# A change to a kernel

A Trainium2 kernel in raw Bass. Each change is traced through the code before it is run; then its result is given, and at the end why.

## The inputs

From the reference program:

~~~python
D_MODEL = 1024
BATCH = 1
SEQ = 256
DEPTH = 2
N_HEADS_A = 8
HEAD_DIM_A = 64
KV_LATENT = 256
IDX_HEADS = 8
IDX_DIM = 64
TOPK_MAX = 256
Q_BLOCK = 128
SSM_D_INNER = 1024
SSM_HEADS = 16
SSM_HEAD_DIM = SSM_D_INNER // SSM_HEADS
SSM_GROUPS = 2
SSM_STATE = 128
SSM_CONV = 4
SSM_CHUNK = 128
SC_WIDTH = D_MODEL
SC_CONV = 3
D_FF = -(-8 * D_MODEL // (3 * 256)) * 256
EPS = 1e-6
A_SIZES = (N_HEADS_A * HEAD_DIM_A, KV_LATENT, IDX_HEADS * IDX_DIM, IDX_DIM, IDX_HEADS)
B_SIZES = (SSM_D_INNER, SSM_D_INNER + 2 * SSM_GROUPS * SSM_STATE, SSM_HEADS)
D_IN_EVEN = sum(A_SIZES) + sum(B_SIZES)
D_OUT_EVEN = N_HEADS_A * HEAD_DIM_A + SSM_D_INNER
DEPTH_2 = 1
NORM_EPS = 1e-6
HG_HEADS = 4
HG_KDIM = 128
HG_VDIM = 128
HG_CHUNK = 64
HG_WIDTH = HG_HEADS * HG_KDIM
ATT_GROUPS = ((128, 1), (512, 4), (2048, 16))
ATT_N_GROUPS = 3
ATT_HEADS_PER_GROUP = 4
ATT_HEAD_DIM = 64
ATT_BLOCK = 128
ATT_WIDTH = ATT_N_GROUPS * ATT_HEADS_PER_GROUP * ATT_HEAD_DIM
PEER_HEADS = 8
def setup_inputs(seed=0):
    out = dict(first_inputs(seed))
    for name, value in second_inputs(seed + 1).items():
        if name != "x":
            out[name + "_2"] = value
    return out
def setup_inputs(seed=0):
    import zlib
    import numpy as np
    out = dict(_drawn_inputs(seed))
    spreads = {}
    factors = {'l0_kv_norm': 4.246,
     'l1_ffn_norm': 2.712,
     'norm1_g_2': 2.761,
     'hg_norm_g_2': 13.186,
     'hg_lb_logits_2': 43.493,
     'q_norm_g_2': 6.319,
     'k_norm_g_2': 25.147,
     'norm2_g_2': 24.288}
    for name, (base, spread) in spreads.items():
        noise = np.random.default_rng([zlib.crc32(name.encode()), seed]).standard_normal(out[name].shape)
        drawn = base * np.exp(spread * noise) if base else spread * noise
        out[name] = __import__('jax').numpy.asarray(drawn.astype(out[name].dtype))
    for name, factor in factors.items():
        out[name] = (out[name] * factor).astype(out[name].dtype)
    return out
~~~

## The kernel

This version passes the check below. Parts that the changes do not touch are left out, as marked.

~~~python
from contextlib import ExitStack
import concourse.bass as bass
import numpy as np
from concourse import mybir
ALU = mybir.AluOpType
ACT = mybir.ActivationFunctionType
AX = mybir.AxisListType
F32 = mybir.dt.float32
F32R = mybir.dt.float32r
U32 = mybir.dt.uint32
P = 128
S = 256
NT = S // P
D = 1024
KC = D // P
# ... lines 16 to 32 left out
PEER_H, PEER_K, NKEYS = 8, 16, 128
GATED = 56
EARLY = NKEYS - GATED
BUILD_ITERS = 2
BUILD_UNITS = GATED // BUILD_ITERS
PICKED = 32
T = S - PICKED
LANES = P // PICKED
FETCH = 3
GROUPS_OF_4 = T // 4
BUILD_GROUPS = GROUPS_OF_4 // BUILD_ITERS
assert BUILD_UNITS == BUILD_GROUPS
# ... lines 45 to 70 left out
class Phase:
    def __init__(self, name, iters, units, first):
        assert iters == 1 or units % SLOTS == 0
        self.name, self.iters, self.units, self.first = name, iters, units, first
# ... lines 75 to 79 left out
def stream_phases():
    out = [("l0_index", 1, 8),
           ("l0_feature", 1, 16),
           ("l0_z", 1, KC),
           ("l0_out", 1, 12)]
    out += pipeline_phases("ffn0", FC, 4, 2)
    out += pipeline_phases("sc", KC, 2, 3)
    out += pipeline_phases("ffn1", FC, 4, 2)
    out += [("l2_token", 1, KC + 2),
            ("l2_mix", 1, 24),
# ... lines 90 to 96 stand in the diff
        phases[name] = Phase(name, iters, units, first)
        first += iters * units
    return phases, first
PHASES, NUNITS = stream_phases()
def loop_turns(n, m, q):
    return len(range(q, n, m))
X_BANKS = (6, 7, 2, 3, 6, 7, 2, 3, 6, 7, 6, 7)
def bank_turns():
# ... lines 105 to 134 left out
    for n, name, chunks in ((1, "ffn0", FC), (2, "sc", KC), (3, "ffn1", FC)):
# ... lines 136 to 161 left out
    out += [(f"early{q}", 4 + q, EARLY // 4) for q in range(4)]
# ... lines 163 to 165 left out
    out += [(f"acc6_{k}", (4, 5, 0, 2, 3, 1, 7, 6)[k], 1) for k in range(8)]
    out += [(f"picked_rows{k}", (4, 0, 5, 2)[k], 1) for k in range(4)]
# ... lines 168 to 171 left out
    used, full, at = [0] * 8, [0] * 8, {}
    for name, bank, iters in bank_turns():
        at[name] = (bank, used[bank], full[bank])
# ... lines 175 to 179 left out
def build(nc, stream, x, vec, row, row2, kv_w, br_w, key_w, u_rows, v_rows, gain_row, spill, out):
# ... lines 181 to 185 left out
    with ctx:
# ... lines 187 to 301 left out
        G = arena[:, 0:NKEYS * T].rearrange("p (i t) -> p i t", t=T)
        copies = arena[:, NKEYS * T:NKEYS * T + D]
        fetched = arena[:, NKEYS * T + D:NKEYS * T + (1 + FETCH) * D].rearrange("p (b f) -> p b f", b=FETCH)
# ... lines 305 to 310 left out
        pick_rms = rows[:, 4 * PICKED:4 * PICKED + 1]
# ... lines 312 to 314 left out
        by_feature = G[:, GATED:GATED + KC, :]
# ... lines 316 to 336 left out
        def ev(name):
            if name not in events:
                events[name] = sem(name)
            return events[name]
        def number(phase, e, i=0, k=1, more=0):
# ... lines 342 to 346 left out
        def turn_of(phase, e, i=0, more=0):
# ... lines 348 to 350 left out
        def unit_in(phase, e, i=0):
# ... lines 352 to 356 left out
        def unit_used(phase, e, i=0):
# ... lines 358 to 360 left out
        def before_turn(name, i=0):
            bank, n, _ = TURNS[name]
            return bank_free[bank], i + n
        def fills(name):
            return bank_full[TURNS[name][0]], 1
        def full(name, i=0):
            bank, _, n = TURNS[name]
            return bank_full[bank], i + (n + 1)
        def frees(name):
            return bank_free[TURNS[name][0]], 1
        def read_out(name, i=0):
            bank, n, _ = TURNS[name]
            return bank_free[bank], i + (n + 1)
        def bank(name):
            return psum[TURNS[name][0]]
# ... lines 376 to 394 left out
        def over_chunks(eng, name, chunks, m, up, body, chain=None, per=0, second=None):
# ... lines 396 to 410 left out
            if second:
                second(f"{name}_tail", PHASES[f"{name}_tail"].units - 1, 0)
# ... lines 413 to 426 left out
        def _(sp):
            for t in range(NT):
                sp.dma_start(X[:, t, :], x[t * P:(t + 1) * P, :]).then_inc(ev("x_loaded"), 16)
            spill_late = []
            def copy_last_tokens():
                sp.wait_ge(ev("h_scaled"), 4)
                sp.dma_start(fetched[:, 0, :], gain_row.partition_broadcast(P)).then_inc(ev("copies_in"), 16)
                for g in range(LANES):
                    lanes = slice(g * PICKED, (g + 1) * PICKED)
                    sp.dma_start(copies[lanes, :], X[last_tokens, 1, :]).then_inc(ev("copies_in"), 16)
                    sp.dma_start(pick_rms[lanes, :], stat[last_tokens, 7:8]).then_inc(ev("copies_in"), 16)
            def spread_picks():
                sp.wait_ge(ev("pick_index"), 1)
                for g in range(LANES):
                    lanes = slice(g * PICKED, (g + 1) * PICKED)
                    sp.dma_start(pick_index[lanes, :], index_u[last_tokens, lanes]).then_inc(ev("pick_index_in"), 16)
                    sp.dma_start(pick_gate[lanes, :], SEL[last_tokens, 1, 2, lanes]).then_inc(ev("pick_gate_in"), 16)
            def spill_one(n):
                sp.wait_ge(*read_out(f"build{n % 3}", n // 3))
                sp.dma_start(spill[n], stage[:, n % STAGED, :]) \
                    .then_inc(ev(f"spilled{n % STAGED}"), 16)
            def back_one(n):
                sp.dma_start(back[:, n % BACK, :], spill[n]).then_inc(ev(f"back{n % BACK}_in"), 16)
            for p in PHASES.values():
                if p.iters == 1:
                    for e in range(p.units):
                        if p.first + e >= SLOTS:
                            sp.wait_ge(split[slot(p.name, e)], turn_of(p.name, e))
                        sp.dma_start(ring[:, slot(p.name, e), :], stream[p.first + e]) \
                            .then_inc(loaded[slot(p.name, e)], 16)
                    if p.name == "l0_index":
                        sp.dma_start(kvw, kv_w).then_inc(ev("kv_w_loaded"), 16)
                elif p.name == "peer_build":
                    for n in range(GATED):
                        i, e = n // BUILD_UNITS, n % BUILD_UNITS
                        sp.wait_ge(split[slot(p.name, e)], turn_of(p.name, e, i))
                        sp.dma_start(ring[:, slot(p.name, e), :], stream[p.first + n]) \
# ... lines 464 to 468 left out
                elif p.name == "peer_rest":
                    for n in range(GATED):
                        i, e = n // 4, n % 4
                        sp.wait_ge(split[slot(p.name, e)], turn_of(p.name, e, i))
                        sp.dma_start(ring[:, slot(p.name, e), :], stream[p.first + n]) \
                            .then_inc(loaded[slot(p.name, e)], 16)
                        if n > SLOTS and n - SLOTS + BACK - 1 < GATED:
                            sp.wait_ge(ev("reweighed"), n - SLOTS)
                            back_one(n - SLOTS + BACK - 1)
                elif p.name == "peer_late":
                    for n in range(EARLY):
                        i, e = n // 4, n % 4
                        sp.wait_ge(split[slot(p.name, e)], turn_of(p.name, e, i))
                        sp.dma_start(ring[:, slot(p.name, e), :], stream[p.first + n]) \
# ... lines 483 to 485 left out
                        if n == EARLY - BACK - 2:
                            for b in range(STAGED):
                                sp.wait_ge(ev(f"spilled{b}"), 16 * loop_turns(GATED, STAGED, b))
                            sp.wait_ge(*full("G3", GROUPS_OF_4 // 4 - 1))
                        if EARLY - BACK - 2 <= n < EARLY - 2:
                            back_one(n - (EARLY - BACK - 2))
                else:
                    with sp.Fori(0, p.iters) as i:
                        for e in range(p.units):
                            sp.wait_ge(split[slot(p.name, e)], turn_of(p.name, e, i))
                            sp.dma_start(ring[:, slot(p.name, e), :],
                                         stream[bass.ds(i * p.units + (p.first + e), 1), :, :]
                                         .rearrange("u p f -> p (u f)")).then_inc(loaded[slot(p.name, e)], 16)
                    if p.name == "peer_early0":
# ... lines 500 to 508 stand in the diff
        @block.gpsimd
        def _(pool):
            chain = Chain(pool, pool_chain)
            chain(nc.gpsimd.memset(ones[:], 1.0))
# ... lines 513 to 537 left out
            def fetch(s):
                if s == 0:
                    pool.wait_ge(ev("copies_made"), 1)
                    pool.wait_ge(ev("pick_index_in"), 16 * LANES)
# ... lines 542 to 544 left out
                nc.gpsimd.indirect_dma_start(fetched[:, s % FETCH, :], None, (u_rows if s < PICKED else v_rows),
                                             bass.IndirectOffsetOnAxis(pick_index[:, k:k + 1], 0)) \
                    .then_inc(ev(f"fetched{s % FETCH}"), 16)
            def make_selector():
                pool.wait_ge(ev("copies_made"), 1)
                chain(nc.gpsimd.memset(selector[:], 0.0))
                into = selector[:, P - PICKED:P]
                for g in range(LANES):
                    chain(nc.gpsimd.tensor_tensor(into, into, ident[:, g * PICKED:(g + 1) * PICKED], ALU.add))
                pool.sem_inc(ev("selector_made"), 1)
            for p in PHASES.values():
                if p.name in ("peer_late", "peer_rest"):
                    continue
                if p.name == "peer_build":
                    begun = 0
                    for n in range(GATED):
                        split_unit(p.name, n % BUILD_UNITS, n // BUILD_UNITS)
# ... lines 562 to 565 left out
                        if n in FETCH_UNITS:
                            assert FETCH_UNITS[n] == begun
# ... lines 568 to 588 left out
        def _(pe):
            mm = nc.tensor.matmul
            def transposes(name, blocks):
# ... lines 592 to 594 left out
                last.then_inc(*fills(name))
# ... lines 596 to 673 left out
            def attention_step(name, i, n, logits, values):
                if i < n:
                    for bk, parts in enumerate(logits(i)):
# ... lines 677 to 679 left out
                        last.then_inc(*fills(f"{name}_s{i}_{bk}"))
# ... lines 681 to 686 left out
                if i >= 2:
# ... lines 688 to 694 left out
                    last.then_inc(*fills(f"{name}_o{i - 2}"))
            def mixer0():
# ... lines 697 to 708 left out
                def index_logits(j):
# ... lines 710 to 716 left out
                    last.then_inc(*fills(name))
                def keys_of_latents(j):
# ... lines 719 to 724 left out
                    last.then_inc(*fills(f"KT{j}"))
                def values_of_latents(t):
# ... lines 727 to 730 left out
                    last.then_inc(*fills(f"V{t}"))
# ... lines 732 to 750 left out
                def attend(i):
                    if i < HEAD_GROUPS:
# ... lines 753 to 761 left out
                        last.then_inc(*fills(f"dsa_s{i}"))
# ... lines 763 to 765 left out
                    if i >= 2:
# ... lines 767 to 779 left out
                        if heads[-1] == H_A - 1:
                            last.then_inc(*fills(name))
                def cumulated(i):
# ... lines 783 to 788 left out
                    last.then_inc(*fills(f"ab{i}"))
# ... lines 790 to 793 left out
                def diagonal(n):
# ... lines 795 to 805 left out
                    last.then_inc(*fills(f"yd{n}"))
                def chunk_state(g):
                    pe.wait_ge(ev("xe_ready"), g + 1)
                    pe.wait_ge(*before_turn(f"st{g}"))
                    mm(bank(f"st{g}")[:], BT[:, g * P:(g + 1) * P], XE[:, g * 512:(g + 1) * 512],
                       start=True, stop=True).then_inc(*fills(f"st{g}"))
                def carried(g):
                    pe.wait_ge(*read_out(f"st{g}"))
                    pe.wait_ge(*before_turn(f"yo{g}"))
                    mm(bank(f"yo{g}")[:], CV[:, 10 + g, P:2 * P], PREV[:, g, :], start=True,
                       stop=True).then_inc(*fills(f"yo{g}"))
# ... lines 817 to 819 left out
                for u in range(12):
# ... lines 821 to 824 left out
                    if u == 2:
# ... lines 826 to 831 left out
                        mm(bank("acs")[:, 32:48], ones[:], dts[:, 64:80], start=True, stop=True).then_inc(*fills("acs"))
# ... lines 833 to 835 left out
                    if u == 9:
# ... lines 837 to 841 left out
                        last.then_inc(*fills("cb"))
# ... lines 843 to 904 left out
            def spread_scale(n):
# ... lines 906 to 910 left out
                last.then_inc(*fills(f"rb{n}"))
# ... lines 912 to 949 left out
            def mixer2():
# ... lines 951 to 959 left out
                def same_residues():
                    pe.wait_ge(ev("residues"), 1)
                    for t in range(NT):
# ... lines 963 to 968 left out
                        last.then_inc(*fills(f"same{t}"))
                def key_sums():
                    for j in range(3):
                        pe.wait_ge(ev("qk_sq"), j + 1)
                        pe.wait_ge(*before_turn(f"nssk{j}"))
                        mm(bank(f"nssk{j}")[:], block64, RN[:, j * 512:(j + 1) * 512], start=True,
                           stop=True).then_inc(*fills(f"nssk{j}"))
                def query_sums():
# ... lines 977 to 984 left out
                    last.then_inc(*fills("ssqq"))
                def within():
                    pe.wait_ge(ev("hg_qk"), 1)
                    for j in range(2):
# ... lines 989 to 993 left out
                        last.then_inc(*fills(f"A{j}"))
# ... lines 995 to 999 left out
                def states():
                    for j in range(2):
                        pe.wait_ge(*read_out(f"ksT{j}"))
                    for n in range(3):
# ... lines 1004 to 1008 left out
                        last.then_inc(*fills(f"kv{n}"))
                def outputs(j):
# ... lines 1011 to 1025 left out
                    last.then_inc(*fills(f"ho{j}"))
                def output_sums(j):
                    pe.wait_ge(*read_out(f"ho{j}"))
                    pe.wait_ge(*before_turn(f"hss{j}"))
                    mm(bank(f"hss{j}")[:], ones[:], HT[:, j * 512:(j + 1) * 512], start=True,
                       stop=True).then_inc(*fills(f"hss{j}"))
# ... lines 1032 to 1073 left out
                def branch_a(j, halves=range(2)):
# ... lines 1075 to 1081 left out
                    if 1 in halves:
                        last.then_inc(*fills(f"bra{j}"))
                def branch_b(j):
# ... lines 1085 to 1090 left out
                    last.then_inc(*fills(f"brb{j}"))
# ... lines 1092 to 1118 left out
            def experts():
# ... lines 1120 to 1130 left out
                for j in range(8):
# ... lines 1132 to 1137 left out
                    last.then_inc(*fills(f"ps{j}"))
                for j in range(4):
                    pe.wait_ge(*read_out(f"hT6_{j}"))
                for phase, at in (("peer_early0", 0), ("peer_early1", PHASES["peer_early0"].iters)):
                    with pe.Fori(0, PHASES[phase].iters) as i:
                        for q in range(4):
                            pe.wait_ge(*before_turn(f"early{q}", i + at))
                            feature_apart(bank(f"early{q}"), phase, q, i, n=T)
# ... lines 1146 to 1150 left out
                def scatter(g, i):
# ... lines 1152 to 1158 left out
                    last.then_inc(*fills(name))
                for i in range(BUILD_ITERS):
                    for g in range(BUILD_GROUPS):
                        scatter(g, i)
                        c = i * BUILD_UNITS + g
                        pe.wait_ge(*before_turn(f"build{c % 3}", c // 3))
                        feature_apart(bank(f"build{c % 3}"), "peer_build", g, i, n=T)
                def late_unit(n):
                    phase, at = ("peer_late", n) if n < EARLY else ("peer_rest", n - EARLY)
                    pe.wait_ge(ev("late_act"), n + 1)
                    for half in range(2):
                        pe.wait_ge(*half_split(phase, at % 4, at // 4, half))
                        for c in range(4):
                            k = 4 * half + c
                            high, low = weights(phase, at % 4, half, slice(c * P, (c + 1) * P))
                            dst = bank(f"acc6_{k}")
                            if n == 0:
                                pe.wait_ge(*before_turn(f"acc6_{k}"))
                            mm(dst[:, 0:2 * T], high, A2[:, :, n % 2, 0:T], start=n == 0, stop=False,
                               skip_group_check=True)
                            last = mm(dst[:, 0:T], low, A_hi[:, n % 2, 0:T], start=False, stop=n == NKEYS - 1,
                                      skip_group_check=True)
                            if n == NKEYS - 1:
                                last.then_inc(ev("features_summed"), 1)
                        if n < NKEYS - 1:
                            last.then_inc(halves_used, 1)
                for n in range(NKEYS):
                    late_unit(n)
                pe.wait_ge(ev("selector_made"), 1)
                pe.wait_ge(ev("pick_used"), 2 * PICKED)
# ... lines 1189 to 1206 stand in the diff
            ffn(1, "ffn0")
            norm(2)
            short_conv()
            norm(3)
# ... lines 1211 to 1216 left out
        def _(act):
            A = nc.scalar.activation
            chain = Chain(act, scalar_chain)
            def round_unit(phase, e, i=0, halves=range(2)):
                act.wait_ge(*unit_in(phase, e, i))
                for k in halves:
                    if not isinstance(i, int) or 2 * (PHASES[phase].first + e) + k >= HSLOTS:
                        act.wait_ge(halves_used, number(phase, e, i, 2, k + 1 - HSLOTS))
                    A(w_hi[:, half_slot(phase, e, k), :], ring[:, slot(phase, e), k * HALF:(k + 1) * HALF],
                      ACT.Copy).then_inc(rounded, 1)
            def follow(phase, e, i=0, halves=range(2)):
                at = PHASES[phase].first + e + AHEAD + (i * PHASES[phase].units if isinstance(i, int) else 0)
# ... lines 1229 to 1233 left out
            def scale_on_diagonal(n):
                act.wait_ge(ev("inverse_rms"), NTH[n] + 1)
                for t in range(NT):
                    ins = A(diag[:, t * P:(t + 1) * P], ident[:], ACT.Copy, scale=stat[:, 6 + t:7 + t])
                ins.then_inc(ev("diag"), 1)
            def high(n, gain, parts=range(4)):
                for j in parts:
                    act.wait_ge(*full(f"hT{n}_{j}"))
                    A(h_hi[:, 2 * j, :], bank(f"hT{n}_{j}")[:, 0:S], ACT.Copy, scale=vcol(gain, 2 * j))
                    A(h_hi[:, 2 * j + 1, :], bank(f"hT{n}_{j}")[:, S:2 * S], ACT.Copy,
# ... lines 1244 to 1269 left out
            def attention_step(name, i, lg, pt, widths):
# ... lines 1271 to 1275 left out
                if 1 <= i <= n:
                    w = widths[i - 1]
                    for bk in range((w + 511) // 512):
                        act.wait_ge(*full(f"{name}_pT{i - 1}_{bk}"))
                        w1 = min(512, w - 512 * bk)
                        A(pt[:, (i - 1) % 2, 512 * bk:512 * bk + w1], bank(f"{name}_pT{i - 1}_{bk}")[:, 0:w1],
                          ACT.Copy).then_inc(*frees(f"{name}_pT{i - 1}_{bk}"))
            def mixer0():
# ... lines 1284 to 1286 left out
                def index_queries(j):
                    act.wait_ge(*unit_used("l0_index", 2 * j + 1))
                    A(F0[:, 2 * j - 1:2 * j + 1, :], bank(f"idx{j}")[:].rearrange("p (c t) -> p c t", t=S),
                      ACT.Copy).then_inc(*frees(f"idx{j}"))
                def queries(j):
                    act.wait_ge(*unit_used("l0_feature", 2 * j + 1))
                    A(F0[:, 5 + 2 * j:7 + 2 * j, :], bank(f"q{j}")[:].rearrange("p (c t) -> p c t", t=S),
                      ACT.Copy).then_inc(*frees(f"q{j}"))
# ... lines 1295 to 1325 left out
                A(CT.rearrange("p c t -> p (c t)"), bank("cT")[:], ACT.Copy).then_inc(*frees("cT"))
# ... lines 1327 to 1329 left out
                for m in range(2):
                    act.wait_ge(*full(f"KT{m}"))
                    A(KT[:, 2 * m:2 * m + 2, :], bank(f"KT{m}")[:].rearrange("p (c t) -> p c t", t=S),
                      ACT.Copy).then_inc(*frees(f"KT{m}"))
                relu(4)
                relu(5)
                for t in range(NT):
                    act.wait_ge(*full(f"V{t}"))
                    A(V0[:, t, :], bank(f"V{t}")[:], ACT.Copy).then_inc(*frees(f"V{t}"))
                def attend(i):
                    if 1 <= i <= HEAD_GROUPS:
                        act.wait_ge(*full(f"dsa_pT{i - 1}"))
                        A(PT0[:, (i - 1) % 2, :], bank(f"dsa_pT{i - 1}")[:], ACT.Copy).then_inc(*frees(f"dsa_pT{i - 1}"))
# ... lines 1343 to 1358 left out
                for u in range(12):
# ... lines 1360 to 1362 left out
                    if u == 9:
                        act.wait_ge(*full("BT"))
                        A(BT, bank("BT")[:, 0:2 * P], ACT.Copy).then_inc(*frees("BT"))
# ... lines 1366 to 1377 left out
                def state_copied(g):
                    act.wait_ge(*full(f"st{g}"))
                    A(PREV[:, g, :], bank(f"st{g}")[:], ACT.Copy).then_inc(*frees(f"st{g}"))
                for k in range(KC):
# ... lines 1382 to 1395 left out
                    if k == 5:
                        act.wait_ge(*full("oT0"))
                        A(A_hi[:], bank("oT0")[:].rearrange("p (c t) -> p c t", t=S), ACT.Copy).then_inc(ev("oT_high"), 1)
                    if k == 6:
                        decay(6)
                def gate(n):
                    t, h = n // 2, n % 2
                    act.wait_ge(*unit_used("l0_z", KC - 1))
# ... lines 1404 to 1431 left out
                A(h_hi[:, 2:4, :], bank("oT1")[:].rearrange("p (c t) -> p c t", t=S), ACT.Copy).then_inc(ev("oT_high"), 1)
# ... lines 1433 to 1449 left out
            def ffn(n, name):
                def body(phase, e, q, turn, i, j):
# ... lines 1452 to 1455 left out
                    for k, part in enumerate(("gate", "up")):
# ... lines 1457 to 1459 left out
                        A(LOW[:, q % 2, k, :], bank(f"{name}_{part}{q % 2}")[:, S:2 * S],
                          ACT.Copy).then_inc(ev(f"{name}_low"), 1)
# ... lines 1462 to 1477 left out
            def mixer2():
# ... lines 1479 to 1481 left out
                for k in range(4):
                    act.wait_ge(*unit_used("l2_token", KC - 1))
                    A(VT[:, k // 2, (k % 2) * 512:(k % 2 + 1) * 512], bank(f"tok_{k}")[:],
                      ACT.Copy, scale=stat[:, 6 + k // 2:7 + k // 2]).then_inc(*frees(f"tok_{k}"))
                    if k == 1:
                        follow("l2_token", KC)
                act.wait_ge(*unit_used("l2_token", KC + 1))
# ... lines 1489 to 1494 left out
                def mix_used(p):
# ... lines 1496 to 1509 left out
                    elif p < 10:
# ... lines 1511 to 1513 left out
                        act.sem_inc(ev("qk_sq"), 1)
                    else:
                        A(to, to, ACT.Silu).then_inc(ev("mix_silu"), 1)
                def recurrent(p):
# ... lines 1518 to 1525 left out
                    if p == 8:
                        for j in range(2):
                            act.wait_ge(*full(f"ksT{j}"))
                            A(KST[:, 4 * j:4 * j + 4, :], bank(f"ksT{j}")[:].rearrange("p (n f) -> p n f", f=P),
                              ACT.Copy).then_inc(*frees(f"ksT{j}"))
# ... lines 1531 to 1554 left out
                def recurrent_out(j):
                    act.wait_ge(*full(f"ho{j}"))
                    A(HT[:, j * 512:(j + 1) * 512], bank(f"ho{j}")[:], ACT.Square)
                    A(HG[:, j * 512:(j + 1) * 512], bank(f"ho{j}")[:], ACT.Copy).then_inc(*frees(f"ho{j}"))
# ... lines 1559 to 1579 left out
                A(YBT.rearrange("p c t -> p (c t)"), bank("ybT")[:], ACT.Copy).then_inc(*frees("ybT"))
# ... lines 1581 to 1584 left out
            def experts():
                for i in range(2):
                    for q in range(2):
# ... lines 1588 to 1591 left out
                        A(QP[:, bass.ds(i * 4 + 2 * q, 2), :], bank(f"pq{q}")[:].rearrange("p (c t) -> p c t", t=S),
                          ACT.Copy).then_inc(*frees(f"pq{q}"))
# ... lines 1594 to 1596 left out
                for j in range(8):
                    if j < 4:
                        act.wait_ge(ev("h_scaled"), j + 1)
                        A(h_hi[:, 2 * j:2 * j + 2, :], bank(f"hT6_{j}")[:].rearrange("p (c t) -> p c t", t=S),
                          ACT.Copy).then_inc(ev("scaled_high"), 1)
                    act.wait_ge(*full(f"ps{j}"))
                    h0 = 4 * (j % 4 // 2)
                    A(PS[:, j // 4, h0:h0 + 4, j % 2, :], bank(f"ps{j}")[:].rearrange("p (h c) -> p h c", c=NKEYS),
                      ACT.Copy).then_inc(*frees(f"ps{j}"))
                def activated(u):
                    act.wait_ge(ev("early_sum"), u + 1)
                    A(chunk(GATED + u), bank(f"early{u % 4}")[:, 0:T], ACT.Gelu).then_inc(*frees(f"early{u % 4}"))
                before_last = 4 * PHASES["peer_early0"].iters
                for u in range(EARLY):
                    phase, at = ("peer_early0", u) if u < before_last else ("peer_early1", u - before_last)
                    follow(phase, at % 4, at // 4)
                    act.wait_ge(*unit_used(phase, at % 4, at // 4))
                    A(chunk(GATED + u), bank(f"early{u % 4}")[:, T:2 * T], ACT.Copy).then_inc(ev("early_low"), 1)
                    if u >= 1:
                        activated(u - 1)
                    for t, after in enumerate((32, 58)):
# ... lines 1618 to 1621 left out
                    if u == before_last:
                        for t in range(NT):
                            act.wait_ge(*full(f"sel{t}"))
                            A(selT[:, :, t * P:(t + 1) * P],
                              bank(f"sel{t}")[:, 0:3 * P].rearrange("p (w t) -> p w t", w=3),
                              ACT.Copy).then_inc(*frees(f"sel{t}"))
                activated(EARLY - 1)
                def staged(c):
                    act.wait_ge(ev("build_sum"), c + 1)
                    A(stage[:, c % STAGED, :], bank(f"build{c % 3}")[:, 0:T],
                      ACT.Gelu).then_inc(*frees(f"build{c % 3}"))
                act.wait_ge(ev("pick_index_in"), 16 * LANES)
                act.wait_ge(ev("pick_gate_in"), 16 * LANES)
                for n in range(GROUPS_OF_4):
                    i, g = n // BUILD_GROUPS, n % BUILD_GROUPS
                    act.wait_ge(*full(f"G{n % 4}", n // 4))
                    A(G[:, 0:GATED, 4 * n:4 * n + 4],
                      bank(f"G{n % 4}")[:].rearrange("p (t k) -> p k t", t=4)[:, 0:GATED, :],
                      ACT.Copy).then_inc(ev("gates_copied"), 1)
                    follow("peer_build", g, i)
                    if n == GATED - 1:
                        for q in range(4):
                            act.wait_ge(*read_out(f"G{q}", GROUPS_OF_4 // 4 - 1))
                        A(A_hi[:, 0, 0:T], G[:, GATED, :], ACT.Copy).then_inc(ev("late_high"), 1)
                    if n >= STAGED:
                        act.wait_ge(ev(f"spilled{n % STAGED}"), 16 * (n // STAGED))
                    act.wait_ge(*unit_used("peer_build", g, i))
                    A(stage[:, n % STAGED, :], bank(f"build{n % 3}")[:, T:2 * T], ACT.Copy).then_inc(ev("build_low"), 1)
# ... lines 1650 to 1652 left out
                def late_half(n, half):
                    if n < NKEYS:
                        phase, at = ("peer_late", n) if n < EARLY else ("peer_rest", n - EARLY)
                        round_unit(phase, at % 4, at // 4, (half,))
                def late_step(n):
                    phase, at = ("peer_late", n) if n < EARLY else ("peer_rest", n - EARLY)
                    nxt = n + 1
                    act.wait_ge(*(unit_used(phase, at % 4 - 1, at // 4) if at else
                                  unit_used("peer_build", BUILD_UNITS - 1, BUILD_ITERS - 1) if n == 0 else
                                  unit_used("peer_late", 3, EARLY // 4 - 1)))
                    if nxt >= EARLY:
                        act.wait_ge(ev("reweighed"), nxt - EARLY + 1)
                    A(A_hi[:, nxt % 2, 0:T], chunk(GATED + nxt if nxt < EARLY else nxt - EARLY),
                      ACT.Copy).then_inc(ev("late_high"), 1)
                    if n:
                        late_half(n + 1, 1)
                    late_half(n + 2, 0)
                for n in range(NKEYS - 1):
                    late_step(n)
# ... lines 1672 to 1677 stand in the diff
            act.wait_ge(ev("vecs_loaded"), 16)
            high(0, "attn_norm", (0,))
            round_unit("l0_index", 0, 0, (0,))
            high(0, "attn_norm", (1,))
# ... lines 1682 to 1699 left out
        def _(dve):
# ... lines 1701 to 2078 left out
            def mixer2():
# ... lines 2080 to 2104 left out
                def mix_scaled(p):
# ... lines 2106 to 2108 left out
                    dve.sem_inc(ev("mix_scaled"), 1)
# ... lines 2110 to 2192 left out
                for i in range(NT * 4 + 2):
# ... lines 2194 to 2197 left out
                    if i < 2:
# ... lines 2199 to 2202 left out
                        dve.sem_inc(ev("hss_ms"), 1)
# ... lines 2204 to 2228 left out
                        recurrent_gated(j + 2)
                add_to_residual(5, "l2_out", 7)
            def experts():
                chain(V.tensor_copy(iota16, iota128[:, 0:16]))
# ... lines 2233 to 2239 stand in the diff
                        V.tensor_tensor(hidden, hidden, chunk(GATED + u), ALU.add).then_inc(ev("early_sum"), 1)
                        emitted.append(u)
                for t in range(NT):
                    for h in range(PEER_H):
                        for k in range(2):
# ... lines 2245 to 2253 left out
                            summed_early(1)
# ... lines 2255 to 2260 left out
                        summed_early(1)
# ... lines 2262 to 2268 left out
                    half = slice(t * 256, (t + 1) * 256)
                    chain(V.tensor_copy(IF[:, t, :, :, :].rearrange("p h k c -> p (h k c)"),
                                        I16[:, half].bitcast(U32)))
                    chain(V.tensor_scalar(PU2[:, 0, :].bitcast(U32), PU[:, t, :].bitcast(U32), 4, None,
# ... lines 2273 to 2283 stand in the diff
                            chosen = psum[n % 3][:].rearrange("p (f a) -> p f a", a=16)
                            chain(V.tensor_tensor(chosen, places[:, k, 32 * n:32 * n + 32].unsqueeze(2)
                                                  .broadcast_to([P, 32, 16]),
                                                  iota16.unsqueeze(1).broadcast_to([P, 32, 16]), ALU.is_equal))
# ... lines 2288 to 2291 left out
                            summed_early(1)
                for t in range(NT):
                    dve.wait_ge(ev("top_exp"), t + 1)
                    chain(V.tensor_reduce(PF[:, 0, 0:PEER_H], TS[:, t, :, :], AX.X, ALU.add))
                    chain(V.reciprocal(PF[:, 1, 0:PEER_H], PF[:, 0, 0:PEER_H]))
                    V.tensor_tensor(SEL[:, t, 2, :].rearrange("p (h c) -> p h c", h=PEER_H), TS[:, t, :, :],
                                    PF[:, 1, 0:PEER_H].unsqueeze(2).broadcast_to([P, PEER_H, 16]),
                                    ALU.mult).then_inc(ev("chosen"), 1)
# ... lines 2300 to 2313 stand in the diff
                    if s == 0:
                        dve.wait_ge(ev("copies_made"), 1)
                    if s == PICKED:
                        dve.wait_ge(ev("pick_gelu"), 1)
                        dve.wait_ge(ev("pick_gate_in"), 16 * LANES)
                        chain(V.tensor_tensor(pick_weight, pick_act, pick_gate, ALU.mult))
                    dve.wait_ge(ev(f"fetched{s % FETCH}"), 16 * (s // FETCH + 1))
                    if s < PICKED:
                        ins = V.scalar_tensor_tensor(b, b, 1.0, copies, ALU.mult, ALU.mult,
# ... lines 2323 to 2331 left out
                def one_hots(n):
# ... lines 2333 to 2338 left out
                    second = selT[:, 1, 4 * n:4 * n + 4]
                    V.tensor_tensor(OH2[:, n % 2, :, :], iota.unsqueeze(1).broadcast_to([P, 4, P]),
                                    second.unsqueeze(2).broadcast_to([P, 4, P]),
# ... lines 2342 to 2348 left out
                                    ALU.mult).then_inc(*frees(name))
                def summed_build(n):
                    i, g = n // BUILD_GROUPS, n % BUILD_GROUPS
                    dve.wait_ge(*unit_used("peer_build", g, i))
                    dve.wait_ge(ev("build_low"), n + 1)
# ... lines 2354 to 2361 stand in the diff
                    summed_build(n - 2)
                    if n in PICK_GROUPS:
                        pick(PICK_GROUPS.index(n))
                V.memset(mx8[:], 0.0).then_inc(*frees("iota"))
                weigh(GROUPS_OF_4 - 2)
# ... lines 2367 to 2377 left out
                def low(n):
                    dve.wait_ge(ev("late_high"), n + 1)
                    V.tensor_tensor(A_lo[:, n % 2, 0:T], chunk(GATED + n if n < EARLY else n - EARLY),
                                    A_hi[:, n % 2, 0:T].bitcast(F32), ALU.subtract).then_inc(ev("late_act"), 1)
# ... lines 2382 to 2385 left out
                last = PHASES["peer_build"].iters - 1
                for k in range(2):
                    dve.wait_ge(*half_split("peer_build", BUILD_UNITS - 1, last, k))
# ... lines 2389 to 2392 left out
                def split_late(n, half):
                    if n < NKEYS:
                        phase, at = ("peer_late", n) if n < EARLY else ("peer_rest", n - EARLY)
                        split_unit(phase, at % 4, at // 4, (half,))
                for n in range(NKEYS):
# ... lines 2398 to 2401 left out
                    if n in (EARLY - 4, EARLY - 3):
                        reweigh(n + 4 - EARLY)
                    if n >= EARLY and n - EARLY + 2 < GATED:
                        reweigh(n - EARLY + 2)
                    if n in PICK_UNITS:
# ... lines 2407 to 2425 stand in the diff
            norm_late(0, "attn_norm", 1)
            mixer0()
            norm_late(1, "ffn0_norm", 2)
            ffn(1, "ffn0")
            norm_late(2, "conv_norm", 3)
# ... lines 2431 to 2438 left out
def _features(w):
    n = w.shape[1] // P
    return w.reshape(KC, P, n, P).transpose(2, 1, 0, 3).reshape(n, P, UNIT)
# ... lines 2442 to 2453 left out
def _columns(v):
    return v.reshape(-1, P).T
def _layout(a):
# ... lines 2457 to 2470 left out
    pu = a["peer_u_2"][0].reshape(P, NKEYS, KC, P).transpose(1, 3, 2, 0).reshape(NKEYS, P, UNIT)
    pv = a["peer_v_2"][0].reshape(P, NKEYS, D).transpose(1, 0, 2)
    small = np.concatenate([iw, dt, np.zeros((D, P - NSMALL), np.float32)], axis=1)
    stream = np.concatenate([
# ... lines 2475 to 2478 left out
        _pipelined([np.stack([gate_c[j], v[j], gate_b[j]]) for j in range(KC)], _rows(a["l1_out_w"])),
# ... lines 2480 to 2484 left out
    assert len(stream) == NUNITS, (len(stream), NUNITS)
# ... lines 2486 to 2498 left out
def kernel(**inputs):
# ... lines 2500 to 2505 left out
    spill = nc.dram_tensor("spill", (GATED, P, T), F32, kind="Internal").ap()
# ... lines 2507 to 2510 left out
~~~

## The check

Each version is built for the chip and then run in the instruction-level simulator with its race detector on. The run must end, and the outputs must be finite and agree with the reference within bounds. A version can fail by a data race, a semaphore race, a deadlock, NaN or inf, wrong values, a read of memory that it has not written, or a refusal by the build. The simulator fills memory that was never written with NaN and refuses most reads of bytes that still belong to an earlier tile.

## Change 1, to the kernel above

~~~diff
--- before.py
+++ after.py
@@ -90,7 +90,7 @@
             ("l2_gates", 1, 16),
             ("l2_out", 1, 8),
             ("peer_q", 2, 4)]
-    out += [("peer_early0", EARLY // 4 - 2, 4), ("peer_early1", 2, 4), ("peer_build", BUILD_ITERS, BUILD_UNITS),
+    out += [("peer_early0", EARLY // 4 - 1, 4), ("peer_early1", 1, 4), ("peer_build", BUILD_ITERS, BUILD_UNITS),
             ("peer_late", EARLY // 4, 4), ("peer_rest", GATED // 4, 4)]
     phases, first = {}, 0
     for name, iters, units in out:
@@ -500,9 +500,9 @@
                         copy_last_tokens()
                     if p.name == "peer_early1":
                         spread_picks()
-            for k in (0, 2, 1, 3):
+            for n, k in enumerate((0, 2, 1, 3)):
                 t, h = k // 2, k % 2
-                sp.wait_ge(*read_out(f"picked_rows{k}"))
+                sp.wait_ge(ev("rows_added"), n + 1)
                 sp.dma_start(out[t * P:(t + 1) * P, h * HALF:(h + 1) * HALF],
                              X[:, t, h * HALF:(h + 1) * HALF]).then_inc(stored, 16)
             sp.wait_ge(stored, 16 * 4)
@@ -1189,18 +1189,17 @@
                 for half in range(2):
                     cols = slice(half * HALF, (half + 1) * HALF)
                     first, second = f"picked_rows{half}", f"picked_rows{2 + half}"
-                    pe.wait_ge(*before_turn(second))
+                    pe.wait_ge(ev("by_feature"), 2 * half + 2)
                     mm(bank(second)[:], selector[:], expert_sum[:, cols], start=True, stop=False, skip_group_check=True)
-                    pe.wait_ge(*before_turn(first))
                     for c in range(4):
                         k, at = 4 * half + c, slice(c * P, (c + 1) * P)
                         pe.wait_ge(ev("by_feature"), k + 1)
                         last = nc.tensor.transpose(bank(first)[:, at], by_feature[:, k, 0:P], ident[:])
                         if c == 3:
-                            last.then_inc(*fills(first))
+                            last.then_inc(ev("rows_in_bank"), 1)
                         last = mm(bank(second)[0:T - P, at], by_feature[:, k, P:T], ident[:], start=False, stop=c == 3,
                                   skip_group_check=True)
-                    last.then_inc(*fills(second))
+                    last.then_inc(ev("rows_in_bank"), 1)
             norm(0)
             mixer0()
             norm(1)
@@ -1672,6 +1671,9 @@
                     if n == PICK_UNITS[PICKED - 21] + 1:
                         act.wait_ge(ev("pick_used"), PICKED)
                         A(pick_act, pick_act, ACT.Gelu).then_inc(ev("pick_gelu"), 1)
+                for k in range(KC):
+                    act.wait_ge(ev("features_summed"), k + 1)
+                    A(by_feature[:, k, :], bank(f"acc6_{k}")[:, 0:T], ACT.Copy).then_inc(ev("features_copied"), 1)
             act.dma_start(vecs[:], vec).then_inc(ev("vecs_loaded"), 16)
             act.wait_ge(ev("ident_made"), 1)
             chain(A(att[:, 0:1], ones[:, 0:1], ACT.Sqrt))
@@ -2233,7 +2235,7 @@
                 emitted = []
                 def summed_early(n):
                     for u in range(len(emitted), min(len(emitted) + n, EARLY)):
-                        phase, at = ("peer_early0", 0) if u < EARLY - 8 else ("peer_early1", EARLY - 8)
+                        phase, at = ("peer_early0", 0) if u < EARLY - 4 else ("peer_early1", EARLY - 4)
                         dve.wait_ge(*unit_used(phase, u % 4, (u - at) // 4))
                         dve.wait_ge(ev("early_low"), u + 1)
                         hidden = bank(f"early{u % 4}")[:, 0:T]
@@ -2273,11 +2275,13 @@
                                           ALU.logical_shift_right))
                     chain(V.tensor_scalar(PU2[:, 1, :].bitcast(U32), PU[:, t, :].bitcast(U32), 15, None,
                                           ALU.bitwise_and))
+                    summed_early(1)
                     for n in range(4, 8):
                         dve.wait_ge(*read_out(f"ps{n}"))
                     places = psum[3][:, 0:256].rearrange("p (k f) -> p k f", k=2)
                     chain(V.tensor_copy(places.rearrange("p k f -> p (k f)"),
                                         PU2.rearrange("p k f -> p (k f)").bitcast(U32)))
+                    summed_early(1)
                     for k in range(2):
                         for n in range(4):
                             two = slice(2 * n, 2 * n + 2)
@@ -2300,14 +2304,11 @@
                     dve.wait_ge(ev("chosen"), t + 1)
                 chain(V.scalar_tensor_tensor(index_f, SEL[:, 1, 0, :], float(NKEYS), SEL[:, 1, 1, :], ALU.mult, ALU.add))
                 V.tensor_copy(index_u, index_f).then_inc(ev("pick_index"), 1)
-                summed_early(EARLY - 8 - len(emitted))
+                assert len(emitted) == EARLY - 4
                 for t in range(NT):
                     dve.wait_ge(*read_out(f"sel{t}"))
                 iota = bank("iota")[:, 0:P]
                 chain(V.tensor_copy(iota, iota128[:]))
-                dve.wait_ge(ev("copies_in"), 16 * (1 + 2 * LANES))
-                V.scalar_tensor_tensor(copies, copies, pick_rms, fetched[:, 0, :], ALU.mult,
-                                       ALU.mult).then_inc(ev("copies_made"), 1)
                 def pick(s):
                     b = fetched[:, s % FETCH, :]
                     k = s % PICKED
@@ -2354,8 +2355,13 @@
                     hidden = bank(f"build{n % 3}")[:, 0:T]
                     V.tensor_tensor(hidden, hidden, stage[:, n % STAGED, :], ALU.add).then_inc(ev("build_sum"), 1)
                 one_hots(0)
+                summed_early(1)
                 one_hots(1)
-                summed_early(8)
+                summed_early(1)
+                dve.wait_ge(ev("copies_in"), 16 * (1 + 2 * LANES))
+                V.scalar_tensor_tensor(copies, copies, pick_rms, fetched[:, 0, :], ALU.mult,
+                                       ALU.mult).then_inc(ev("copies_made"), 1)
+                summed_early(2)
                 for n in range(2, GROUPS_OF_4):
                     one_hots(n)
                     weigh(n - 2)
@@ -2407,19 +2413,14 @@
                         pick(20 + PICK_UNITS.index(n))
                     split_late(n + 2, 0)
                 for k in range(KC):
-                    dve.wait_ge(ev("features_summed"), k + 1)
-                    b = bank(f"acc6_{k}")
-                    V.tensor_copy(by_feature[:, k, :], b[:, 0:T]).then_inc(ev("features_copied"), 1)
                     dve.wait_ge(ev("features_copied"), k + 1)
-                    V.tensor_tensor(by_feature[:, k, :], by_feature[:, k, :], b[:, T:2 * T],
-                                    ALU.add).then_inc(*frees(f"acc6_{k}"))
-                    dve.wait_ge(*read_out(f"acc6_{k}"))
-                    dve.sem_inc(ev("by_feature"), 1)
-                for k in (0, 2, 1, 3):
+                    V.tensor_tensor(by_feature[:, k, :], by_feature[:, k, :], bank(f"acc6_{k}")[:, T:2 * T],
+                                    ALU.add).then_inc(ev("by_feature"), 1)
+                for n, k in enumerate((0, 2, 1, 3)):
                     t, cols = k // 2, slice(k % 2 * HALF, (k % 2 + 1) * HALF)
-                    dve.wait_ge(*full(f"picked_rows{k}"))
+                    dve.wait_ge(ev("rows_in_bank"), n + 1)
                     V.tensor_tensor(X[:, t, cols], X[:, t, cols], bank(f"picked_rows{k}")[:],
-                                    ALU.add).then_inc(*frees(f"picked_rows{k}"))
+                                    ALU.add).then_inc(ev("rows_added"), 1)
             dve.wait_ge(ev("vecs_loaded"), 16)
             final = vecs[:, VEC["final_norm"][0]:VEC["final_norm"][1]]
             chain(V.tensor_tensor(final, final, vecs[:, VEC["norm1"][0]:VEC["norm1"][1]], ALU.mult))
~~~

### Trace

1. Inventory, in the diff's order.
   - `stream_phases`: `peer_early0` goes from 16 to 17 trips and `peer_early1` from 2 to 1. EARLY = 128 - 56 = 72, so 72 // 4 = 18 trips in total.
   - `sp` tail: output stores wait on `rows_added` instead of `bank_free` turns.
   - PE tail: waits become `by_feature`; increments become `rows_in_bank`. Banks 4, 0, 5, 2.
   - ACT tail: ACT now copies `acc6_k` columns 0:T into `by_feature` and increments `features_copied`.
   - DVE `summed_early`: threshold goes from 64 to 68.
   - DVE selection loop: two extra `summed_early(1)` per t.
   - DVE after `pick_index`: an assert replaces the catch-up call, and the `copies` scaling leaves this place.
   - DVE build start: the last four sums are interleaved, and the `copies` scaling lands here.
   - DVE tail: the first copy is removed, `by_feature` is incremented directly, and `rows_in_bank` / `rows_added` are used.

2. Does the unit stream keep its size? Early units: 17·4 + 1·4 = 68 + 4 = 72, as before with 64 + 8. `first` of `peer_build` is unchanged, so `assert len(stream) == NUNITS` is unaffected. `assert iters == 1 or units % SLOTS == 0` admits the new `peer_early1` through its first clause.

3. Does the new assert `len(emitted) == EARLY - 4` hold? The printed `summed_early(1)` calls, by indentation:
   - inside t, h, k: 2·8·2 = 32;
   - inside t, h: 2·8 = 16;
   - the two new ones inside t: 4;
   - inside t, k, n: 2·2·4 = 16.

   The sum is 68, and EARLY - 4 = 68. Without the four new calls it is 64, which matches the old EARLY - 8. The assert holds.

4. Phase index inside `summed_early`. u = 67 gives `peer_early0`, u % 4 = 3, trip 16, the last of 17. u = 68 gives `peer_early1`, at = 68, trip 0. ACT has `before_last = 4 * 17 = 68`, which agrees. PE runs `Fori(0, 17)` with at = 0, then `Fori(0, 1)` with at = 17, so the bank turns stay consecutive.

5. `peer_early1` now has iters = 1. Which code selects on iters? The `sp` program reads `if p.iters == 1:` and, for such phases, issues the `e in range(p.units)` loads and then only `if p.name == "l0_index": sp.dma_start(kvw, kv_w)`. Next comes `elif p.name == "peer_build":`, with no gap in the printed text between them. The loads are well formed: `turn_of(p.name, e)` and `stream[p.first + e]` for e = 0..3.

6. Where is `spread_picks()` called? The lines `if p.name == "peer_early0":` and `if p.name == "peer_early1": spread_picks()` stand at the indentation of `with sp.Fori(0, p.iters) as i:`. They are therefore inside the final `else:` and not after the whole if-chain.
   - Old version: `peer_early1` had iters = 2, missed `p.iters == 1`, reached the `else`, and ran `spread_picks()`.
   - New version: iters = 1 takes the first branch, the `else` is skipped, and `spread_picks()` is never emitted.
   - `peer_early0` has 17 trips and still reaches `copy_last_tokens()`.

7. What depended on that call? `spread_picks` holds the printed increments of `pick_index_in` and `pick_gate_in`: four DMAs of 16 each, 64 per semaphore. The waits are:
   - ACT, before the build loop: `act.wait_ge(ev("pick_index_in"), 16 * LANES)`, then the same for `pick_gate_in`. LANES = 128 // 32 = 4, so the value needed is 64.
   - Pool, in `fetch(0)`: `pool.wait_ge(ev("pick_index_in"), 16 * LANES)`.
   - DVE, at `s == PICKED`: `pick_gate_in` at 64.

   `ev` creates the semaphore on demand, so the name still builds. Its value stays 0. Lines 464 to 468 inside `peer_build` are not shown; the diff does not touch them, and the old call already supplied the full 64 that the waits ask for.

8. Consequence by hand. ACT finishes `activated(71)` and then stops at `pick_index_in >= 64` with value 0. ACT never does `gates_copied`, the build rounding or the `stage` copy (`build_low`). PE's build units need rounded weights, which come from ACT. DVE `summed_build(0)` waits for `build_low` >= 1. `sp` in `peer_build` waits on split turns and on read-outs of `build` banks. Nothing in this ring can advance, and no engine left running can raise `pick_index_in`.

9. Does anything fault before that point? The `copies` scaling now follows `one_hots(1)` and two of the last four early sums, and still carries `wait_ge(copies_in, 16 * (1 + 2 * LANES))` = 144. `copy_last_tokens` issues 1 + 8 DMAs = 144. The Pool routines `make_selector` and `fetch(0)` still wait for `copies_made`. Selection scratch uses banks 0 to 3 and the early sums use banks 4 to 7, so the two added calls meet no shared bank. ACT at u = 68 calls `activated(67)`, needing `early_sum` 68, which DVE reaches in the selection loop before it waits for `read_out("sel")`. No circle there.

10. Tail, briefly.
    - `picked_rows2` is bank 5 = `acc6_1`, guarded by `by_feature` 2; `picked_rows0` is bank 4 = `acc6_0`, also covered.
    - For half 1, `by_feature` 4 covers bank 2 (`acc6_3`) and bank 0 (`acc6_2`).
    - `rows_in_bank` rises in order rows0, rows2, rows1, rows3, the same order as `(0, 2, 1, 3)` on DVE and `sp`.
    - ACT reads an `acc6` bank, then DVE waits `features_copied` k + 1 before reading it. This matters because the Trainium skill's PSUM page counts two engines reading one bank and quadrant together as a collision.
    - ACT writes fp32 from PSUM to SBUF, which is legal.

    The tail closes, though it is never reached.

11. Weighing. The finding of steps 5 to 8 is certain on every schedule: reducing `peer_early1` to one trip removes the only printed producer of `pick_index_in` and `pick_gate_in`, while their waits remain. No earlier race or refused operand shows in the printed lines. The forecast is a hang, with ACT and Pool waiting for 64 on a semaphore that stays at 0.

Verdict before the run: it deadlocks (chance of passing: 3 in 100).

### Result

The version deadlocked.

~~~text
DeadlockException: Deadlock detected!
simulate(): machine quiescent with 38 timeline(s) still parked — deadlock:
  core 0 I-13683: parked on SemWait { wait: SyncWait { sync_type: semaphore, id: 157, ant_name: Some("pick_index_in"), wait_mode: sem_ge_imm, wait_value: Some(64), wait_reg: None }, receive_overhead_ns: 4 }
  core 0 I-17858: parked on SemWait { wait: SyncWait { sync_type: semaphore, id: 236, ant_name: Some("gates_copied"), wait_mode: sem_ge_imm, wait_value: Some(1), wait_reg: None }, receive_overhead_ns: 7 }
  core 0 I-2233: parked on SemWait { wait: SyncWait { sync_type: semaphore, id: 157, ant_name: Some("pick_index_in"), wait_mode: sem_ge_imm, wait_value: Some(64), wait_reg: None }, receive_overhead_ns: 8 }
  core 0 I-725: parked on SemWait { wait: SyncWait { sync_type: semaphore, id: 123, ant_name: Some("bank4_free"), wait_mode: sem_ge_imm, wait_value: Some(74), wait_reg: None }, receive_overhead_ns: 0 }
  core 0 I-7608: parked on SemWait { wait: SyncWait { sync_type: semaphore, id: 109, ant_name: Some("first_halves_split"), wait_mode: sem_ge_imm, wait_value: Some(349), wait_reg: None }, receive_overhead_ns: 29 }
[cut]
~~~

## Trying a fix

Steps 5 to 8 already found this fault: two printed waits are parked on `pick_index_in` for 64, and steps 6 and 7 show why it stays 0. The repair must supply the four index and gate DMA pairs after `peer_early1`'s loads, in the branch that phase now takes. The message is cut.

~~~diff
--- before.py
+++ after.py
@@ -457,4 +457,6 @@
                     if p.name == "l0_index":
                         sp.dma_start(kvw, kv_w).then_inc(ev("kv_w_loaded"), 16)
+                    elif p.name == "peer_early1":
+                        spread_picks()
                 elif p.name == "peer_build":
                     for n in range(GATED):
@@ -499,6 +501,4 @@
                     if p.name == "peer_early0":
                         copy_last_tokens()
-                    if p.name == "peer_early1":
-                        spread_picks()
             for n, k in enumerate((0, 2, 1, 3)):
                 t, h = k // 2, k % 2
~~~

Both semaphores reach 64 once `pick_index` is raised. `sp` now waits for it before loading any build unit. DVE first needs sum 68, so ACT must not look beyond unit 71 by unit 67; four-unit phases with several trips cap SLOTS at 4, so this likely holds. The later `copies` scaling needs only early units. The remaining risk is the build phase and the rewritten tail, which the hang hid; the printed tail counts close. Chance of passing: 85 in 100.

The patched version passed the check.

The run confirms that issuing `spread_picks()` after `peer_early1`'s loads ends the hang and that the changed tail passes; the patched version was not run on a chip. It cures the fault and gives up no part of the change. The forecast's room for ACT's look-ahead rested on left-out values of SLOTS and AHEAD. Moving the test below the whole if-chain would also restore the call, whatever the trip count.

## Why change 1 failed

The deciding rule comes from the code: a wait for 64 needs producers that are issued. In the earlier passing kernel `peer_early1` had two trips, so it reached the `else:`; that alone protected the call. The Trainium skill's page on debugging hangs lists unsatisfiable semaphore waits as a cause of kernel hangs, so a chip would hang too (not run).

The trace in hindsight. The forecast was right. Steps 5 to 7 decided it.

Step 8 is weaker in two places. "DVE `summed_build(0)` waits for `build_low` >= 1" likely names a later wait than the one reached: the loop calls `weigh(n - 2)` before `summed_build(n - 2)`, and the message shows a park on `gates_copied` at 1. The body of `weigh` is left out. Its claim that ACT never does "the build rounding" rests on the omitted body of `follow` and the unprinted AHEAD, which may round some build units early.

The result settles step 3: the assert on 68 sums let the build finish. The failing run does not test the tail of step 10, but the patched version contains that tail unchanged and passed.

To carry over. When a phase's trip count changes to 1, check every branch that tests `iters == 1` and list the calls that stand only in the other branch, with the semaphores they increment.
